# A change to a kernel

A Trainium2 kernel in Tile. Each change is traced through the code before it is run; then its result is given, and at the end why.

## The inputs

From the reference program:

~~~python
D_MODEL = 2048
BATCH = 1
SEQ = 256
DEPTH = 1
MEM_LEN = 256
NORM_EPS = 1e-6
D_FF = 5632
ATTN_HEADS = 16
ATTN_KV_HEADS = 4
ATTN_GROUP = ATTN_HEADS // ATTN_KV_HEADS
HEAD_DIM = 64
WINDOW = 128
BLOCK = 128
ATTN_WIDTH = ATTN_HEADS * HEAD_DIM
KV_WIDTH = ATTN_KV_HEADS * HEAD_DIM
RWKV_HEADS = 16
RWKV_HEAD_SIZE = 64
RWKV_WIDTH = RWKV_HEADS * RWKV_HEAD_SIZE
DECAY_RANK = 64
AAA_RANK = 64
GATE_RANK = 160
GN_EPS = 64e-5
RWKV_COLS = 3 * RWKV_WIDTH + DECAY_RANK + AAA_RANK + GATE_RANK
GATE_COLS = 2 * D_MODEL
IN_COLS = ATTN_WIDTH + 2 * KV_WIDTH + RWKV_COLS + GATE_COLS
CROSS_HEADS = 4
CROSS_HEAD_DIM = 128
CROSS_WIDTH = CROSS_HEADS * CROSS_HEAD_DIM
NEG_INF = -1e30
kernel_name = "hybrid_swa_sink_rwkv7_gated_macaron"
~~~

The reference program's inputs, by name, type and shape:

~~~text
x: float32 [1, 256, 2048]
mem: float32 [1, 256, 2048]
ffn1_norm: float32 [1, 2048]
ffn1_w_gate: float32 [1, 2048, 5632]
ffn1_w_up: float32 [1, 2048, 5632]
ffn1_w_down: float32 [1, 5632, 2048]
mix_norm: float32 [1, 2048]
w_in: float32 [1, 2048, 8992]
attn_sinks: float32 [1, 16]
rwkv_mu: float32 [1, 3360]
rwkv_w0: float32 [1, 1024]
rwkv_w2: float32 [1, 64, 1024]
rwkv_a0: float32 [1, 1024]
rwkv_a2: float32 [1, 64, 1024]
rwkv_g2: float32 [1, 160, 1024]
rwkv_k_k: float32 [1, 16, 64]
rwkv_k_a: float32 [1, 16, 64]
rwkv_r_k: float32 [1, 16, 64]
rwkv_ln_w: float32 [1, 1024]
rwkv_ln_b: float32 [1, 1024]
w_proj_attn: float32 [1, 1024, 2048]
w_proj_rwkv: float32 [1, 1024, 2048]
w_out: float32 [1, 2048, 2048]
cross_norm: float32 [1, 2048]
mem_norm: float32 [1, 2048]
w_cross_q: float32 [1, 2048, 512]
w_cross_kv: float32 [1, 2048, 1024]
w_cross_o: float32 [1, 512, 2048]
ffn2_norm: float32 [1, 2048]
ffn2_w_gate: float32 [1, 2048, 5632]
ffn2_w_up: float32 [1, 2048, 5632]
ffn2_w_down: float32 [1, 5632, 2048]
final_norm: float32 [2048]
~~~

## The kernel

This version passes the check below. Parts that the changes do not touch are left out, as marked.

~~~python
from contextlib import ExitStack, nullcontext
import concourse.bass as bass
import concourse.tile as tile
from concourse import mybir
from concourse._compat import with_exitstack
F32 = mybir.dt.float32
F32R = mybir.dt.float32r
AF = mybir.ActivationFunctionType
ALU = mybir.AluOpType
AX = mybir.AxisListType
PSUM = bass.MemoryType.PSUM
DRAM = bass.MemoryType.DRAM
P = 128
T = 256
D = 2048
DFF = 5632
KD = D // P
EPS = 1e-6
GN_EPS = 64e-5
NEG = -1e30
DECAY = 0.6065306597126334
ATTN_W, KV_W, RW = 1024, 256, 1024
C_RW = ATTN_W + 2 * KV_W
C_GATE = C_RW + 3360
KU = 2
UP, DOWN = 2.0**40, 2.0**-40
GROUPS = ((0, 4), (4, 4), (8, 3))
N4 = 23
AHEAD, LOADED = 2, 4
SEVEN, SEVEN_DOWN = (0, 2, 4), ((2, 4, 6), (2, 4))
class Act:
    def __init__(self, hi, lo, per):
        self.parts, self.per, self.done = (hi, lo), per, set()
    def at(self, part, c, n=None):
        t, i = self.parts[part][c // self.per], c % self.per
        return t[:, i, :] if n is None else t[:, i : i + n, :]
class Interleave:
    def __init__(self):
        self.groups, self.seen = {}, set()
    def group(self, name, limit):
        self.groups[name] = (limit, [])
    def spawn(self, name, steps):
        self.groups[name][1].append(steps)
    def tick(self):
        for limit, queue in self.groups.values():
            for steps in queue[:limit]:
                if next(steps, self) is self:
                    queue.remove(steps)
    def until(self, met):
        for _ in range(10000):
            if met():
                return
            self.tick()
        raise RuntimeError("nothing brings it about")
    def drain(self):
        self.until(lambda: not any(q for _, q in self.groups.values()))
# ... lines 57 to 70 left out
def weight_plan(a):
    w = {n: v[0] for n, v in a.items() if "_w_" in n or n.startswith("w_")}
    yield from feed_forward_plan(w["ffn1_w_gate"], w["ffn1_w_up"], w["ffn1_w_down"], False)
    yield None
    w_in = w["w_in"]
    cols = [0, 512, ATTN_W]
    for c in cols:
        yield w_in, 0, KD, c, 512
    yield w_in, 0, KD, C_RW + 3 * RW, 288
    for h in range(2):
        yield w_in, 0, KD, C_RW + RW + h * 512, 512
    for n in range(4):
        yield w_in, 0, KD, C_GATE + n * 512, 512
        yield w["w_proj_attn"], 0, 8, n * 512, 512
    for h in range(2):
        yield w_in, 0, KD, C_RW + h * 512, 512
        yield w_in, 0, KD, C_RW + 2 * RW + h * 512, 512
    for n in range(4):
        yield w_in, 0, KD, C_GATE + D + n * 512, 512
    for n in range(4):
        yield w["w_proj_rwkv"], 0, 8, n * 512, 512
    for n in range(4):
        yield w["w_out"], 0, KD, n * 512, 512
    yield w["w_cross_kv"], 0, KD, 0, 512
    yield w["w_cross_q"], 0, KD, 0, 512
    yield w["w_cross_kv"], 0, KD, 512, 512
    for n in range(4):
        yield w["w_cross_o"], 0, 4, n * 512, 512
    yield None
    yield from feed_forward_plan(w["ffn2_w_gate"], w["ffn2_w_up"], w["ffn2_w_down"], True)
@with_exitstack
def decoder_layer(ctx: ExitStack, tc: tile.TileContext, a: dict, out: bass.AP):
    nc = tc.nc
    act, dve, pool, pe = nc.scalar, nc.vector, nc.gpsimd, nc.tensor
    cpool = ctx.enter_context(tc.tile_pool(name="const", bufs=1))
    xtp = ctx.enter_context(tc.tile_pool(name="xt", bufs=1))
    wp = ctx.enter_context(tc.tile_pool(name="w", bufs=3))
    stat = ctx.enter_context(tc.tile_pool(name="stat", bufs=3))
    ps = ctx.enter_context(tc.tile_pool(name="ps", bufs=3, space=PSUM))
    dram = ctx.enter_context(tc.tile_pool(name="dram", bufs=1, space=DRAM))
    bg = Interleave()
    bg.group("const", 1)
    bg.group("feat", 1)
    bg.group("attn", 2)
    bg.group("ew", 1)
# ... lines 116 to 118 left out
    def f32(x):
        return x.bitcast(F32)
    def acc():
        return ps.tile([P, 512], F32, tag="acc", name="acc")
    def mm():
        return ps.tile([P, 512], F32, tag="mm", name="mm")
    def tr():
        return ps.tile([P, 512], F32, tag="tr", name="tr", bufs=2)
    def wait_for(name):
        while name not in bg.seen:
            yield
    def idle(n):
        for _ in range(n):
            yield
    ones = cpool.tile([P, P], F32, name="ones")
    pool.memset(ones[:], 1.0)
    idle_bank = mm()
    for _ in range(9):
        pe.matmul(idle_bank[:, :P], ones[:], ones[:], start=True, stop=True)
    def select(out, in_, pattern, op, fill, base, mult):
        pool.affine_select(
            out=out, in_=in_, pattern=pattern, compare_op=op, fill=fill, base=base,
            channel_multiplier=mult,
        )
    ident = cpool.tile([P, P], F32, name="ident")
    select(ident[:], ones[:], [[-1, P]], ALU.is_equal, 0.0, 0, 1)
    bdup = cpool.tile([P, 2, P], F32, name="bdup")[:, 0, :]
    center = cpool.tile([P, P], F32, name="center")
    def mixer_constants(sp):
        abias = sp.tile([P, 2, P], F32, name="abias")
        pool.memset(abias[:], 0.0)
        select(abias[:, 0, :], abias[:, 0, :], [[1, P]], ALU.is_gt, NEG, 0, -1)
        select(abias[:, 1, :], abias[:, 1, :], [[-1, P]], ALU.is_ge, NEG, 0, 1)
        ups = sp.tile([P, 2, P], F32, name="ups")[:, 0, :]
        pool.memset(ups, UP)
        mask3 = sp.tile([P, 3, P], F32, name="mask3")
        select(mask3[:, 0, :], ups, [[1, P]], ALU.is_gt, 0.0, 0, -1)
        select(mask3[:, 1, :], ups, [[1, P]], ALU.is_ge, 0.0, 0, -1)
        select(mask3[:, 2, :], ups, [[1, P]], ALU.is_ge, 0.0, 0, -1)
        mask_l = sp.tile([P, P], F32, name="mask_l")
        select(mask_l[:], ups, [[-1, P]], ALU.is_gt, 0.0, 0, 1)
        bdones = sp.tile([P, P], F32, name="bdones")
        bdmean = sp.tile([P, P], F32, name="bdmean")
        pool.memset(bdones[:], 0.0)
        pool.memset(bdmean[:], 0.0)
        pool.memset(bdup, 0.0)
        for e in range(2):
            q = slice(64 * e, 64 * e + 64)
            pool.memset(bdones[q, q], 1.0)
            pool.memset(bdmean[q, q], 1.0 / 64)
            pool.memset(bdup[q, q], UP)
        pool.tensor_tensor(center[:], ident[:], bdmean[:], ALU.subtract)
        keep = sp.tile([P, 2, P], F32, name="keep")
        pool.memset(keep[:], 1.0)
        pool.memset(keep[:, :, 0:1], 0.0)
        ones_r = []
        for v in (bdones, bdmean):
            r = sp.tile([P, P], F32R, name="ones_r" + str(len(ones_r)))
            act.copy(r[:], v[:])
            ones_r.append(r)
        return abias, mask3, mask_l, bdones, ones_r, keep
    sinks = cpool.tile([P, 16], F32, name="sinks")
    def row_vectors(rows, name, queue):
        n = len(rows)
        r = cpool.tile([n, P], F32, name=name + "_r")
        v = cpool.tile([P, n], F32, name=name)
        def fetch():
            at = 0
            while at < n:
                src, lo = rows[at]
                m = 1
                while at + m < n and rows[at + m][0] is src and rows[at + m][1] == lo + m * P:
                    m += 1
                queue.dma_start(
                    r[at : at + m, :], src[lo : lo + m * P].rearrange("(c p) -> c p", p=P)
                )
                at += m
        def fill():
            t = tr()
            pe.transpose(t[:, :n], r[:], ident[:n, :n])
            return act.copy(v[:], t[:, :n])
        return v, fetch, fill
    def flat(x):
        x = x[0]
        return x if len(x.shape) == 1 else x.rearrange("h d -> (h d)")
    def chunks(names, n):
        return [(v, c * P) for v in (flat(a[m]) for m in names) for c in range(n)]
# ... lines 206 to 218 left out
    nk_k = cpool.tile([P, 8], F32, name="nk_k")
    ok_a = cpool.tile([P, 8], F32, name="ok_a")
    def late_vectors():
        while "pow" not in at:
            yield
        with tc.issue_after(at["pow"].ins):
            pool.dma_start(sinks[:], a["attn_sinks"].broadcast_to([P, 16]))
            fetch_gains()
            fetch_rv()
        yield from idle(12)
        fill_gains()
        fill_rv()
        dve.tensor_scalar(nk_k[:], k_k, -1.0, None, ALU.mult)
        dve.tensor_scalar(ok_a[:], k_a, -1.0, 1.0, ALU.mult, ALU.add)
    gneps = cpool.tile([P, 1], F32, name="gneps")
    pool.memset(gneps[:], GN_EPS)
    nhalf = cpool.tile([P, 2], F32, name="nhalf")
    pool.memset(nhalf[:], -0.5)
    junk_t = cpool.tile([P, 512], mybir.dt.bfloat16, name="junk")
    plan, units, items, ends = [], [], [], []
    for entry in weight_plan(a):
        if entry is None:
            ends.append(len(units))
            continue
        plan.append(entry)
        w, k0, nk, c0, n = entry
        if not isinstance(w, tuple):
            for k in range(k0, k0 + nk, KU):
                items.append(((len(units),), False))
                units.append((w, k, c0, n))
            continue
        for k in range(k0, k0 + nk, 2 * KU):
            u = len(units)
            units += [(v, k + i, c, 512) for v, c in zip(w, c0) for i in (0, KU)]
            items += [((u + i, u + 2 + i), (k - k0) // KU + i in n) for i in range(2)]
    raws, parts = {}, {}
    at = {"item": 0, "product": 0, "pool": None}
    def load(u, pieces=None):
        if u >= len(units) or u in raws:
            return
        w, k, c0, n = units[u]
        wide = at["pool"] is not None and (u < ends[0] or u >= ends[1] + LOADED)
        m = 2 if wide else 1
        if wide:
            raw = at["pool"].tile([P, m * KU, n], F32, tag="raw2", name="raw2", bufs=4)
        else:
            raw = wp.tile([P, KU, n], F32, tag="raw", name="raw", bufs=4)
        for i in range(m):
            raws[u + i] = raw[:, i * KU : (i + 1) * KU, :]
        for i, queue in pieces or ((slice(0, m * KU), nc.sync),):
            rows = slice((k + i.start) * P, (k + i.stop) * P)
            queue.dma_start(raw[:, i], w[rows, c0 : c0 + n].rearrange("(a p) n -> p a n", p=P))
    def split_unit(u, rows=slice(0, KU)):
        n, raw = units[u][3], raws[u]
        hi = wp.tile([P, KU, n], F32R, tag="hi", name="hi")
        lo = wp.tile([P, KU, n], F32R, tag="lo", name="lo")
        for s in (slice(0, 1), slice(1, 2)) if u < AHEAD else (rows,):
            with tc.issue_after(first.ins) if u < AHEAD else nullcontext():
                at["hi"] = act.copy(hi[:, s], raw[:, s])
            at["lo"] = dve.tensor_tensor(lo[:, s], raw[:, s], f32(hi[:, s]), ALU.subtract)
        return hi, lo
    def two_parts(v, e):
        sp = at["pool"]
        hi = sp.tile([P, KU, 512], F32R, tag="thi" + e, name="thi")
        lo = sp.tile([P, KU, 512], F32R, tag="tlo" + e, name="tlo")
        act.copy(hi[:], v[:])
        dve.tensor_tensor(lo[:], v[:], f32(hi[:]), ALU.subtract)
        return hi, lo
    def divide(i):
        if i >= len(items) or i in parts:
            return
        which, seven = items[i]
        if len(which) == 1:
            parts[i] = split_unit(*which)
            return
        g, u = which
        if not seven:
            parts[i] = split_unit(g), split_unit(u)
            return
        rg, ru = raws[g], raws[u]
        t = [wp.tile([P, KU, 512], F32, tag="raw", name="raw", bufs=4) for _ in range(2)]
        dve.tensor_tensor(t[1][:, 0], ru[:, 0], rg[:, 0], ALU.subtract)
        dve.tensor_tensor(t[0][:, 0], ru[:, 1], ru[:, 0], ALU.subtract)
        dve.tensor_tensor(t[0][:, 1], ru[:, 1], t[1][:, 0], ALU.subtract)
        dve.tensor_tensor(t[1][:, 1], rg[:, 1], t[0][:, 1], ALU.subtract)
        a_ = two_parts(t[0], "a")
        parts[i] = split_unit(g), split_unit(u, slice(1, 2)), (a_, two_parts(t[1], "b"))
    def next_item():
        i = at["item"]
        at["item"] += 1
        u = items[i][0][0]
        for v in range(u, u + (2 * LOADED if at["pool"] is not None else LOADED)):
            load(v)
        divide(i)
        room = AHEAD
        for j in range(i + 1, min(i + 1 + AHEAD, len(items))):
            room -= len(items[j][0])
            if room < 0:
                break
            for v in items[j][0]:
                load(v)
            divide(j)
        return parts[i]
    def product(x: Act, w, skew=False):
        pw, _, nk, _, n = plan[at["product"]]
        assert pw.tensor is w.tensor
        at["product"] += 1
        o = [acc() for _ in range(2)]
        skewed = range(nk - AHEAD * KU - KU, nk, KU) if skew else range(nk, nk)
        for k in range(0, nk - KU * len(skewed), KU):
            bg.until(lambda: all(k + i in x.done for i in range(KU)))
            u = next_item()
            for t in range(2):
                multiply(o[t][:, :n], x, u, k, t, nk)
                bg.tick()
        last = [(k, next_item()) for k in skewed]
        for t in range(2):
            for k, u in last:
                multiply(o[t][:, :n], x, u, k, t, nk)
        return o
    def times(o, x, w, first, last, **how):
        (xh, xl), (hi, lo) = x, w
        pe.matmul(o, xh, hi, start=first, stop=False, **how)
        pe.matmul(o, xh, lo, start=False, stop=False, **how)
        pe.matmul(o, xl, hi, start=False, stop=last, **how)
    def multiply(o, x, u, k, t, nk):
        s = slice(t * P, (t + 1) * P)
        for i in range(KU):
            times(
                o, [x.at(p, k + i)[:, s] for p in range(2)], [w[:, i, :] for w in u],
                k + i == 0, k + i == nk - 1,
            )
    def combinations(sp, x: Act, seven, name, ready=lambda: True, early=True):
        pairs = [q for q in range(max(seven) + 1) if early or q in seven]
        n = 12 if not early else sum(4 if q in seven else 2 for q in pairs)
        parts = [sp.tile([P, n, P], F32R, tag=name + e, name=name + e) for e in ("hi", "lo")]
        c = {"parts": parts, "at": {}, "done": False, "seven": seven, "early": early}
        def work():
            o = 0
            while not ready():
                yield
            for q in pairs:
                while not {2 * q, 2 * q + 1} <= x.done:
                    yield
                t = wp.tile([P, KU, 512], F32, tag="raw", name="raw", bufs=4)
                v = t[:, 0].rearrange("p (k t n) -> p k t n", k=2, t=2)
                f = t[:, 1].rearrange("p (i n) -> p i n", i=4)
                with tc.issue_after(at["lo"].ins):
                    dve.tensor_tensor(
                        t[:, 0].rearrange("p (k n) -> p k n", k=2), f32(x.at(0, 2 * q, 2)),
                        f32(x.at(1, 2 * q, 2)), ALU.add,
                    )
                if q in seven:
                    n = 4
                    dve.tensor_tensor(f[:, 0], v[:, 0, 1], v[:, 1, 1], ALU.add)
                    dve.tensor_tensor(f[:, 1], f[:, 0], v[:, 0, 0], ALU.subtract)
                    dve.tensor_tensor(f[:, 2], v[:, 0, 0], v[:, 0, 1], ALU.subtract)
                    dve.tensor_tensor(f[:, 3], v[:, 1, 0], f[:, 1], ALU.subtract)
                else:
                    n = 2
                    dve.tensor_tensor(f[:, :2], v[:, :, 0], v[:, :, 1], ALU.subtract)
                yield
                s = slice(o, o + n)
                with tc.issue_after(at["hi"].ins):
                    act.copy(parts[0][:, s], f[:, :n])
                yield
                with tc.issue_after(at["lo"].ins):
                    dve.tensor_tensor(parts[1][:, s], f[:, :n], f32(parts[0][:, s]), ALU.subtract)
                c["at"][q] = o
                o += n
                yield
            c["done"] = True
        bg.spawn("mem", work())
        return c
    def product_pair(x: Act, c, w, first, middle, out):
        pw, _, nk, _, seven = plan[at["product"]]
        assert pw[0].tensor is w.tensor and set(seven) <= set(c["seven"])
        at["product"] += 1
        b, begun = {}, set()
        rings = {"p1": mm, "p3": mm, "p5": mm, "p2": acc, "p4": acc, "q": acc}
        def add(to, x_, w_, last=False):
            if to not in b:
                b[to] = rings.get(to, tr)()
            times(b[to][:], x_, w_, to not in begun, last, skip_group_check=True)
            begun.add(to)
        def of_x(t, k):
            bg.until(lambda: k in x.done)
            return [x.at(p, k)[:, t * P : (t + 1) * P] for p in range(2)]
        def of_c(q, i):
            return [p[:, c["at"][q] + i, :] for p in c["parts"]]
        def of_w(parts_, i):
            return [p[:, i, :] for p in parts_]
        for q in range(nk // KU):
            k = KU * q
            if q in seven:
                bg.until(lambda: c["done"] and (q > min(seven) or not bg.groups["feat"][1]))
                g, u, s = next_item()
                end = q == max(seven)
                ta, tb = s
                for i, (to, x_, w_) in enumerate((
                    ("p7", of_c(q, 2), of_w(ta, 0)), ("p6", of_c(q, 1), of_w(ta, 1)),
                    ("p1", of_x(0, k), of_w(g, 0)), ("p2", of_x(0, k + 1), of_w(g, 1)),
                    ("p3", of_c(q, 3), of_w(u, 1)), ("p4", of_x(1, k + 1), of_w(tb, 1)),
                    ("p5", of_c(q, 0), of_w(tb, 0)),
                )):
                    add(to, x_, w_, end and to in ("p1", "p5", "p6", "p7"))
                    if i % 2:
                        bg.tick()
                    if end and to == "p1":
                        first(b)
                if end:
                    middle(b)
                continue
            g, u = next_item()
            early, last = q < max(seven), q == nk // KU - 1
            for to, t, wt in (("p2", 0, g), ("p4", 1, g), ("p3", 0, u), ("p5", 1, u)):
                less = to == "p3" and early and c["early"]
                if to == "p5" and early and not c["early"]:
                    to = "q"
                for i in range(KU):
                    add(
                        to, of_c(q, i) if less else of_x(t, k + i), of_w(wt, i),
                        last and i == KU - 1,
                    )
                if last:
                    out(b, to)
                bg.tick()
    def sums_of(sp):
        return (sp.tile([P, 512], F32, tag="u", name="u", bufs=2) for _ in range(2))
    def gate_and_up(sp, x: Act, c, r, w):
        hb = sp.tile([P, 2, 512], F32, tag="hb", name="hb", bufs=2)
        u2, u3 = sums_of(sp)
        def first(b):
            act.copy(hb[:, 0], b["p1"][:])
        def middle(b):
            dve.tensor_tensor(u2[:], b["p6"][:], hb[:, 0], ALU.add)
            dve.tensor_tensor(u3[:], b["p7"][:], u2[:], ALU.add)
            dve.tensor_tensor(u2[:], b["p5"][:], u2[:], ALU.add)
            while c["next"]:
                bg.spawn("feat", c["next"].pop())
        def out(b, to):
            t = int(to in ("p4", "p5"))
            if to in ("p2", "p4"):
                dve.tensor_tensor(hb[:, t], b[to][:], u3[:] if t else hb[:, 0], ALU.add)
                act.activation(hb[:, t], hb[:, t], AF.Silu, scale=r[t])
            else:
                v = u3 if t else u2
                dve.tensor_tensor(v[:], b[to][:], v[:], ALU.add)
                dve.scalar_tensor_tensor(hb[:, t], v[:], r[t], hb[:, t], ALU.mult, ALU.mult)
        product_pair(x, c, w, first, middle, out)
        return hb
    def down(sp, h: Act, c, w, xs):
        u2, u3 = sums_of(sp)
        def half(x_, v):
            dve.scalar_tensor_tensor(x_, v, 0.5, x_, ALU.mult, ALU.add)
        def first(b):
            act.copy(u3[:], b["p1"][:])
            half(xs[0][0], b["p1"][:])
            half(xs[1][1], b["q"][:])
        def middle(b):
            dve.tensor_tensor(u2[:], b["p6"][:], u3[:], ALU.add)
            dve.tensor_tensor(u3[:], b["p7"][:], u2[:], ALU.add)
            dve.tensor_tensor(u2[:], b["p5"][:], u2[:], ALU.add)
            half(xs[1][0], u3[:])
            half(xs[1][1], u3[:])
            half(xs[0][1], u2[:])
        def out(b, to):
            half(xs[int(to in ("p4", "p5"))][int(to in ("p3", "p5"))], b[to][:])
        product_pair(h, c, w, first, middle, out)
    def feat(tok, cols):
        b = tr()
        for i, col in enumerate(cols):
            for t in range(2):
                o = (2 * i + t) * P
                pe.transpose(b[:, o : o + P], tok[:, t, col : col + P], ident[:])
        return b[:].rearrange("p (c t) -> p c t", c=2)
    def split(x: Act, c, n, src):
        act.copy(x.at(0, c, n), src)
        dve.tensor_tensor(x.at(1, c, n), src, f32(x.at(0, c, n)), ALU.subtract)
        x.done |= set(range(c, c + n))
    class Norm:
        def __init__(self, gain, x=None):
            self.gain = gain
            self.r = None
            self.ss = stat.tile([P, 2, 4], F32, tag="ss", name="ss")
            self.x = x or Act(
                [xtp.tile([P, KD, T], F32R, tag="xhi", name="xhi")],
                [xtp.tile([P, KD, T], F32R, tag="xlo", name="xlo")], KD,
            )
        def block(self, n, src):
            for h in range(2):
                b = feat(src, [2 * h * P, (2 * h + 1) * P])
                for j in range(2):
                    c = 4 * n + 2 * h + j
                    g = self.gain[:, c : c + 1]
                    last = act.activation(self.x.at(0, c), b[:, j, :], AF.Copy, scale=g)
                    dve.scalar_tensor_tensor(
                        self.x.at(1, c), b[:, j, :], g, f32(self.x.at(0, c)),
                        ALU.mult, ALU.subtract,
                    )
                    self.x.done.add(c)
                yield
            with tc.issue_after(last.ins):
                for t in range(2):
                    act.activation(
                        junk_t[:], src[:, t, :], AF.Square, accum_out=self.ss[:, t, n : n + 1]
                    )
            if n == 3:
                yield
                self.r = rstd(self.ss[:])
    def rstd(ss):
        n = ss.shape[1]
        m = stat.tile([P, n], F32, tag="ms", name="ms")
        dve.tensor_reduce(m[:], ss, AX.X, ALU.add)
        dve.tensor_scalar(m[:], m[:], 1.0 / D, EPS, ALU.mult, ALU.add)
        r = stat.tile([P, n], F32, tag="rs", name="rs")
        at["pow"] = pool.tensor_tensor(r[:], m[:], nhalf[:, :n], ALU.pow)
        return [r[:, t : t + 1] for t in range(n)]
    def feed_forward(sp, x, norm: Norm, wg, wu, wd, done, begin_last=lambda: None, last=False):
        if last:
# ... lines 539 to 543 left out
            ):
                sp.tile(shape, dt, tag=tag, name=tag, bufs=bufs)
# ... lines 546 to 550 left out
        for gi, (j0, nj) in enumerate(GROUPS):
            h = Act(
                [sp.tile([P, 16, T], F32R, tag="hhi", name="hhi")],
                [sp.tile([P, 16, T], F32R, tag="hlo", name="hlo")], 16,
            )
            ch = combinations(sp, h, SEVEN_DOWN[nj < 4], "d", early=False)
            def transposed(hb, c):
                for q in range(2):
                    split(h, c + 2 * q, 2, feat(hb, [2 * q * P, (2 * q + 1) * P]))
                    yield
            for j in range(j0, j0 + nj):
# ... lines 562 to 566 left out
                hb = sp.tile([P, 2, 512], F32, tag="hb", name="hb", bufs=2)
# ... lines 568 to 579 left out
            def col(t, n):
                return x[:, t, n * 512 : (n + 1) * 512]
            for n in (0, 2):
# ... lines 583 to 592 left out
                if end:
                    done(n)
                    done(n + 1)
    def blk(d, n):
        return d[:, n * 512 : (n + 1) * 512].rearrange("(t p) n -> p t n", p=P)
    W = {n: v[0] for n, v in a.items()}
    x1d = dram.tile([T, D], F32, name="x1d")
    x3d = dram.tile([T, D], F32, name="x3d")
    md = dram.tile([T, D], F32, name="md")
    grd = dram.tile([T, D], F32, name="grd")
    ld = dram.tile([P, 32, P], F32, name="ld")
    xd = dram.tile([4, 32, 32, 32], F32, name="xd")
    def aligned(sp):
        sp.tile([P, 16], F32, name="shift")
    with tc.tile_pool(name="f1", bufs=1, reuse_waits="tile") as sp:
        aligned(sp)
        at["pool"] = sp
        x = sp.tile([P, 2, D], F32, name="x")
        def col(n):
            return x[:, :, n * 512 : (n + 1) * 512]
# ... lines 613 to 620 left out
        for n in range(4):
            bg.spawn("feat", n1.block(n, col(n)))
        bg.spawn("const", late_vectors())
        hold = {}
        def done1(n):
            if n == 0:
                hold["n"] = Norm(g_mix)
            pool.dma_start(blk(x1d, n), col(n))
            bg.spawn("feat", hold["n"].block(n, col(n)))
        feed_forward(sp, x, n1, W["ffn1_w_gate"], W["ffn1_w_up"], W["ffn1_w_down"], done1)
        n2 = hold["n"]
        bg.drain()
        at["pool"] = None
    with tc.tile_pool(name="mx", bufs=1, reuse_waits="tile") as sp:
        aligned(sp)
        abias, mask3, mask_l, bdones, (bdones_r, bdmean), keep = mixer_constants(sp)
        def t4(name, shape=(P, 4, T), dt=F32):
            return sp.tile(list(shape), dt, tag="t4", name=name, bufs=N4)
        def act_tiles(name, n):
            return Act(
                [t4(name + "hi", dt=F32R) for _ in range(n)],
                [t4(name + "lo", dt=F32R) for _ in range(n)], 4,
            )
        def scaled(pb, r, n=512):
            s = t4("tok", (P, 2, 512))
            for t in range(2):
                act.activation(s[:, t, :n], pb[t][:, :n], AF.Copy, scale=r[t])
            return s
        C4 = [0, P, 2 * P, 3 * P]
        def halves_of(v, hi, lo):
            act.copy(hi, v)
            dve.tensor_tensor(lo, v, f32(hi), ALU.subtract)
            return hi, lo
        def head_sums(ones_, v):
            b = tr()
            for i in range(2):
                pe.matmul(b[:], ones_[:], v[i], start=i == 0, stop=i == 1)
            return b
        def to_features(tok, dst, name):
            for q in (0, 2):
                act.copy(dst[:, q : q + 2, :], feat(tok, C4[q : q + 2]))
                yield
            bg.seen.add(name)
# ... lines 664 to 684 left out
        def attend(kv, qb):
# ... lines 686 to 705 left out
            m = stat.tile([P, 4], F32, tag="m", name="m")
# ... lines 707 to 710 left out
            nm = stat.tile([P, 4], F32, tag="nm", name="nm")
            dve.tensor_scalar(nm[:], m[:], -1.0, None, ALU.mult)
            es = stat.tile([P, 4], F32, tag="es", name="es")
            dve.tensor_tensor(es[:].rearrange("p (e c) -> p e c", e=2), sk, m22, ALU.subtract)
            yield
            den = stat.tile([P, 4], F32, tag="den", name="den")
# ... lines 717 to 753 left out
        for kv in range(4):
            for qb in range(2):
                bg.spawn("attn", attend(kv, qb))
        def shifted(tok, cols, mus, outs, name):
            for q in range(0, len(cols), 2):
                n = len(cols[q : q + 2])
                b = feat(tok, cols[q : q + 2])
                p = sp.tile([P, 2, T + 1], F32, tag="p", name="p", bufs=2)
                pool.memset(p[:, :, 0:1], 0.0)
                act.copy(p[:, :n, 1:], b[:, :n])
                yield
                d = sp.tile([P, 2, T], F32, tag="d", name="d", bufs=2)
                pool.tensor_tensor(d[:, :n], p[:, :n, :T], p[:, :n, 1:], ALU.subtract)
                yield
                for i in range(n):
                    m = mu[:, mus[q + i] : mus[q + i] + 1]
                    dve.scalar_tensor_tensor(
                        outs[q + i], d[:, i, :], m, p[:, i, 1:], ALU.mult, ALU.add
                    )
            bg.seen.add(name)
        def columns(cols, n, mus, outs, name):
            tok = scaled(product(n2.x, W["w_in"]), n2.r, n)
            bg.spawn("feat", shifted(tok, cols, mus, outs, name))
        def columns4(tile_, m0, name):
            columns(C4, 512, [m0 + i for i in range(4)], [tile_[:, i, :] for i in range(4)], name)
        def halves(x):
            return x[:].rearrange("p c (b t) -> p (c b) t", b=2)
        xs = sp.tile([P, 3, T], F32, name="xs")
        xwa, xg = xs[:, 0, :], xs[:, 1:, :]
        columns(
            [0, P, 160], 288, [24, 25, 26], [xs[:, i, :] for i in range(3)], "small"
        )
        cs, ee, e0, aa, at_, bt, dec = [], [], [], [], [], [], []
        keep2 = keep[:].rearrange("p c t -> p (c t)")
        def decay_and_rate():
# ... lines 789 to 797 left out
            for h in range(2):
                cs.append(t4("cs"))
                aa.append(t4("aa"))
                for q in (0, 2):
                    b = [mm() for _ in range(2)]
# ... lines 803 to 817 left out
            for h in range(2):
# ... lines 819 to 825 left out
                mid = stat.tile([P, 8], F32, tag="mid", name="mid")
# ... lines 827 to 830 left out
                dec.append(stat.tile([P, 4], F32, tag="dec", name="dec"))
# ... lines 832 to 836 left out
                e0.append(stat.tile([P, 8], F32, tag="e0", name="e0"))
# ... lines 838 to 984 left out
        def inverse_blocks(h, c):
            x, r = t4("xb", (P, 8, P)), t4("rb", (P, 8, P))
            o = slice(h * 16 + c * 8, h * 16 + c * 8 + 8)
            pool.memset(x[:], 0.0)
            pool.memset(r[:], 0.0)
            for i in range(4):
                q = slice(32 * i, 32 * i + 32)
                pool.dma_start(x[q, :, q], xd[i, o].rearrange("h u t -> u h t"))
                if i:
                    pool.dma_start(r[q, :, : 32 * i], ld[q, o, : 32 * i])
            xb[h, c] = x, r
        rows = [slice(64 * e, 64 * e + 64) for e in range(2)]
        ek = dict(skip_group_check=True)
        yq = {}
        def small(name, tag="sm", bufs=6):
            return sp.tile([P, 2, P], F32, tag=tag, name=name, bufs=bufs)
        def masked(h, js, which):
            sides = ((aa[h], at_[h]), (aa[h], rt[h]), (bt[h], rt[h]))
            b = [tr() for _ in range(2)]
            for i, (m, c) in enumerate(which):
                cs_ = slice(c * P, (c + 1) * P)
                x1, x2 = sides[m]
                for k, j in enumerate(js):
                    o = (2 * i + k) * P
                    for e, r in enumerate(rows):
                        pe.matmul(
                            b[e][:, o : o + P], x1[r, j, cs_], x2[r, j, cs_], start=True, stop=True
                        )
            t = t4("mk", (P, 2, 4, P))
            mask = mask3[:, :2] if which[0][0] == 0 else mask3[:, 1:]
            for e in range(2):
                dve.tensor_tensor(
                    t[:, e].rearrange("p (m k) t -> p m k t", m=2),
                    b[e][:].rearrange("p (m k t) -> p m k t", m=2, k=2),
                    mask.unsqueeze(2).to_broadcast([P, 2, 2, P]), ALU.mult,
                )
            return t
        def pairs(h, q):
            yield from wait_for("inverse")
            yield from wait_for(f"ready{h}")
            js = (2 * q, 2 * q + 1)
            y = yq[h, q] = sp.tile([P, 2, T], F32, tag="yq", name="yq", bufs=3)
            if q == 0:
                for c in range(2):
                    inverse_blocks(h, c)
            yield from idle(4 + 4 * q)
            ah, bh, kh, rh = at_[h], bt[h], aa[h], rt[h]
            s0 = later = None
            for c in range(2):
                cs_ = slice(c * P, (c + 1) * P)
# ... lines 1035 to 1042 left out
                for k, j in enumerate(js):
# ... lines 1044 to 1048 left out
                    if c:
                        pe.matmul(
                            b[:, k * P : (k + 1) * P], ah[:, j, cs_], s0[:, k, :], start=False,
                            stop=True, **ek,
                        )
                u = small("u")
                act.copy(u[:], b[:, : 2 * P].rearrange("p (k f) -> p k f", k=2))
                b = tr()
                for k, j in enumerate(js):
                    for e in range(2):
                        o = (2 * k + e) * P
                        pe.matmul(
                            b[:, o : o + P], rr[:, 4 * e + j, :], x[:, 4 * e + j, :],
                            start=o == 0, stop=True, **ek,
                        )
                nt = sp.tile([P, 4, P], F32, tag="nt", name="nt", bufs=2)
                act.copy(nt[:], b[:].rearrange("p (k t) -> p k t", k=4))
                yield
                vb = mm()
                def stage(lhs, rhs, o, first, name):
                    for k in range(2):
                        for e, r in enumerate(rows):
                            pe.matmul(
                                vb[:, (o + k) * P : (o + k + 1) * P][:, r], lhs(k, e), rhs[:, k, r],
                                start=first and k + e == 0, stop=True, **ek,
                            )
                    s = small(name)
                    act.copy(
                        s[:], vb[:, o * P : (o + 2) * P].rearrange("p (k f) -> p k f", k=2)
                    )
                    return s
                v0 = stage(lambda k, e: x[:, 4 * e + js[k], :], u, 0, True, "v0")
                if c == 0:
                    b = mm()
                    for k, j in enumerate(js):
                        for i, z in enumerate((bh, kh)):
                            o = (2 * k + i) * P
                            pe.transpose(b[:, o : o + P], z[:, j, cs_], ident[:])
                    bk = sp.tile([P, 4, P], F32, tag="bk", name="bk", bufs=2)
                    act.copy(bk[:], b[:].rearrange("p (x f) -> p x f", x=4))
                yield
                v1 = stage(lambda k, e: nt[:, 2 * k + e, :], v0, 0, False, "v1")
                yield
                w = stage(lambda k, e: nt[:, 2 * k + e, :], v1, 2, False, "w")
                yield
                sa = stage(lambda k, e: nt[:, 2 * k + e, :], w, 0, False, "sa")
                yield
                if c == 0:
# ... lines 1097 to 1099 left out
                if c:
                    for k, j in enumerate(js):
                        pe.matmul(
                            b[:, k * P : (k + 1) * P], s0[:, k, :], rh[:, j, cs_], start=k == 0,
                            stop=False, **ek,
                        )
                for k in range(2):
# ... lines 1107 to 1132 left out
            for j in js:
                bg.seen.add(f"y{4 * h + j}")
        yr = Act([], [], 4)
        def finish(h, i):
            yield from wait_for(f"y{4 * h + 2 * i}")
            yield from wait_for(f"y{4 * h + 2 * i + 1}")
            if i == 0:
                yr.parts[0].append(t4("yrhi", dt=F32R))
                yr.parts[1].append(t4("yrlo", dt=F32R))
            f2 = slice((4 * h + 2 * i) * P, (4 * h + 2 * i + 2) * P)
            g2 = sp.tile([P, 2, 2 * P], F32, tag="yq", name="g2", bufs=3)
            pool.memset(g2[:96, 1, :], 0.0)
            pool.dma_start(g2[:, 0, :], W["rwkv_g2"][:P, f2])
            pool.dma_start(g2[96:, 1, :], W["rwkv_g2"][P:, f2])
            y = yq[h, i][:].rearrange("p c t -> p (c t)")
            sq = sp.tile([P, 2 * T], F32, tag="sq", name="sq", bufs=1)
            act.activation(sq[:], y, AF.Square)
            sp_ = t4("sp", (P, 2, 2 * T), dt=F32R)
            sp_ = halves_of(sq[:], sp_[:, 0], sp_[:, 1])
            yield from idle(2)
            b = head_sums(bdmean, sp_)
            act.activation(sq[:], b[:], AF.Sqrt, bias=gneps[:])
            yield
            dve.reciprocal(sq[:], sq[:])
            yield
            b = tr()
            for k in range(2):
                o = b[:, k * T : (k + 1) * T]
                for m in range(2):
                    pe.matmul(
                        o, g2[:, m, k * P : (k + 1) * P], xg[:, m, :], start=k + m == 0,
                        stop=m == 1, **ek,
                    )
            dve.tensor_tensor(y, y, sq[:], ALU.mult)
            for k in range(2):
                f = slice(4 * h + 2 * i + k, 4 * h + 2 * i + k + 1)
# ... lines 1169 to 1187 left out
        for n in range(4):
            pg = product(n2.x, W["w_in"])
            g = t4("gr", (P, 2, 512))
            for t in range(2):
                act.activation(g[:, t, :], pg[t][:], AF.Sigmoid, scale=n2.r[t])
            pool.dma_start(blk(grd, n), g[:])
        mt = act_tiles("mt", 4)
        def merged(m, n):
            yield from idle(4)
            for q in (0, 2):
                split(mt, 4 * n + q, 2, feat(m, C4[q : q + 2]))
                yield
        for n in range(4):
            g, m = t4("gl", (P, 2, 512)), t4("ml", (P, 2, 512))
            pool.dma_start(g[:], blk(grd, n))
            pool.dma_start(m[:], blk(md, n))
            pr = product(yr, W["w_proj_rwkv"])
            for t in range(2):
                dve.tensor_tensor(g[:, t, :], pr[t][:], g[:, t, :], ALU.mult)
                pool.tensor_tensor(m[:, t, :], g[:, t, :], m[:, t, :], ALU.add)
            bg.spawn("feat", merged(m, n))
        n3 = Norm(g_cross)
        nm_ = Norm(g_mem, act_tiles("me", 4))
        def memory():
            for n in range(4):
                s = t4("mem", (P, 2, 512))
                pool.dma_start(s[:], blk(W["mem"], n))
                yield from idle(3)
                yield from nm_.block(n, s)
        x2 = []
        for n in range(4):
            s = t4("x2", (P, 2, 512))
            x2.append(s)
            pool.dma_start(s[:], blk(x1d, n))
            po = product(mt, W["w_out"])
            for t in range(2):
                dve.tensor_tensor(s[:, t, :], po[t][:], s[:, t, :], ALU.add)
            bg.spawn("feat", n3.block(n, s))
            if n == 0:
                bg.spawn("mem", memory())
        km, vm, qc = t4("km"), t4("vm", (P, 2, 512)), t4("qc")
        bg.until(lambda: hasattr(nm_, "r"))
        tok = scaled(product(nm_.x, W["w_cross_kv"]), nm_.r)
        bg.spawn("feat", to_features(tok, km, "km"))
        tok = scaled(product(n3.x, W["w_cross_q"]), n3.r)
        bg.spawn("feat", to_features(tok, qc, "qc"))
        pt = [t4("ptm") for _ in range(2)]
        SC = 128.0**-0.5
        def look_up(t):
# ... lines 1237 to 1239 left out
            m = stat.tile([P, 4], F32, tag="m", name="m")
            nm = stat.tile([P, 4], F32, tag="nm", name="nm")
            den = stat.tile([P, 4], F32, tag="den", name="den")
# ... lines 1243 to 1294 left out
    with tc.tile_pool(name="f2", bufs=1, reuse_waits="tile") as sp:
        aligned(sp)
        at["pool"] = sp
        x = sp.tile([P, 2, D], F32, name="x")
        fins = []
        def fin(n):
            return fins[n // 2][:, n % 2]
        def gain():
            for n in range(4):
                if n % 2 == 0:
                    fins.append(wp.tile([P, KU, 512], F32, tag="raw", name="raw", bufs=4))
                cb = slice(n * 512, (n + 1) * 512)
                pool.dma_start(fin(n), a["final_norm"][cb].unsqueeze(0).broadcast_to([P, 512]))
                yield
        def reload():
            for n in range(4):
                cb = slice(n * 512, (n + 1) * 512)
                yield from idle(20)
                pool.dma_start(x[:, :, cb], blk(x3d, n))
        bg.spawn("const", reload())
        ss = stat.tile([P, 2, 4], F32, tag="ss", name="ss")
        def done2(n):
            for t in range(2):
                xs = x[:, t, n * 512 : (n + 1) * 512]
                act.activation(junk_t[:], xs, AF.Square, accum_out=ss[:, t, n : n + 1])
                if n < 3:
                    pool.tensor_tensor(xs, xs, fin(n), ALU.mult)
# ... lines 1322 to 1339 left out
_INS = [
# ... lines 1341 to 1346 left out
def kernel(**inputs):
# ... lines 1348 to 1353 left out
    for name in _INS:
        v = _np.ascontiguousarray(inputs[name])
        arrays[f"in_{name}_dram"] = v
        args[name] = nc.dram_tensor(
            f"in_{name}_dram", v.shape, mybir.dt.from_np(v.dtype), kind="ExternalInput"
        ).ap()
    out = nc.dram_tensor("out_0_dram", (1, T, D), F32, kind="ExternalOutput").ap()
# ... lines 1361 to 1365 left out
~~~

## The check

Each version is built for the chip and then run in the instruction-level simulator with its race detector on. The run must end, and the outputs must be finite and agree with the reference within bounds. A version can fail by a data race, a semaphore race, a deadlock, NaN or inf, wrong values, a read of memory that it has not written, or a refusal by the build. The simulator fills memory that was never written with NaN and refuses most reads of bytes that still belong to an earlier tile. Tile gives a tile its slot at its first write; tiles of one tag take their slots in the order in which the code first writes them, while other ready work may be reordered; a deadlock over slots is found when the kernel is built. The race detector takes semaphore waits and drains, with what follows from them, as order. Queue order serves between TensorE's matmuls and transposes, except in the row-tile case below; on another engine it does not order a compute instruction's write after an earlier compute instruction's read, whatever the distance. It also counts as data races, when nothing orders them, two engines on one PSUM bank and 32-partition quadrant, reads included; two matmuls from different row tiles of one tiling mode into one bank and quadrant; and two Pool instructions in which different Q7 cores both read or both write the same 16 partitions, the cores being counted from each operand's start partition. A wait on an engine's compute instruction covers its earlier compute instructions. Most reads of SBUF or PSUM bytes last written under another tensor's name are refused, padding included.

## Change 1, to the kernel above

~~~diff
--- before.py
+++ after.py
@@ -28,6 +28,7 @@
 N4 = 23
 AHEAD, LOADED = 2, 4
 SEVEN, SEVEN_DOWN = (0, 2, 4), ((2, 4, 6), (2, 4))
+SEVEN_OUT = (0, 2, 3)
 class Act:
     def __init__(self, hi, lo, per):
         self.parts, self.per, self.done = (hi, lo), per, set()
@@ -89,8 +90,8 @@
         yield w_in, 0, KD, C_GATE + D + n * 512, 512
     for n in range(4):
         yield w["w_proj_rwkv"], 0, 8, n * 512, 512
-    for n in range(4):
-        yield w["w_out"], 0, KD, n * 512, 512
+    for n in (0, 1024):
+        yield (w["w_out"], w["w_out"]), 0, KD, (n, n + 512), SEVEN_OUT
     yield w["w_cross_kv"], 0, KD, 0, 512
     yield w["w_cross_q"], 0, KD, 0, 512
     yield w["w_cross_kv"], 0, KD, 512, 512
@@ -247,12 +248,20 @@
                 items.append(((len(units),), False))
                 units.append((w, k, c0, n))
             continue
+        if len(ends) == 1:
+            for q in range(nk // KU):
+                items.append(((len(units), len(units) + 1), q in n))
+                units += [(v, k0 + KU * q, c, 512) for v, c in zip(w, c0)]
+            continue
         for k in range(k0, k0 + nk, 2 * KU):
             u = len(units)
             units += [(v, k + i, c, 512) for v, c in zip(w, c0) for i in (0, KU)]
             items += [((u + i, u + 2 + i), (k - k0) // KU + i in n) for i in range(2)]
     raws, parts = {}, {}
-    at = {"item": 0, "product": 0, "pool": None}
+    at = {"item": 0, "product": 0, "pool": None, "sevens": False}
+    def sums():
+        return wp.tile([P, KU, 512], F32, tag="raw", name="raw", bufs=4)
+    at["sums"] = sums
     def load(u, pieces=None):
         if u >= len(units) or u in raws:
             return
@@ -278,7 +287,7 @@
             at["lo"] = dve.tensor_tensor(lo[:, s], raw[:, s], f32(hi[:, s]), ALU.subtract)
         return hi, lo
     def two_parts(v, e):
-        sp = at["pool"]
+        sp = at["pool"] or at["parts"]
         hi = sp.tile([P, KU, 512], F32R, tag="thi" + e, name="thi")
         lo = sp.tile([P, KU, 512], F32R, tag="tlo" + e, name="tlo")
         act.copy(hi[:], v[:])
@@ -296,7 +305,7 @@
             parts[i] = split_unit(g), split_unit(u)
             return
         rg, ru = raws[g], raws[u]
-        t = [wp.tile([P, KU, 512], F32, tag="raw", name="raw", bufs=4) for _ in range(2)]
+        t = [at["sums"]() for _ in range(2)]
         dve.tensor_tensor(t[1][:, 0], ru[:, 0], rg[:, 0], ALU.subtract)
         dve.tensor_tensor(t[0][:, 0], ru[:, 1], ru[:, 0], ALU.subtract)
         dve.tensor_tensor(t[0][:, 1], ru[:, 1], t[1][:, 0], ALU.subtract)
@@ -360,7 +369,7 @@
             for q in pairs:
                 while not {2 * q, 2 * q + 1} <= x.done:
                     yield
-                t = wp.tile([P, KU, 512], F32, tag="raw", name="raw", bufs=4)
+                t = at["sums"]()
                 v = t[:, 0].rearrange("p (k t n) -> p k t n", k=2, t=2)
                 f = t[:, 1].rearrange("p (i n) -> p i n", i=4)
                 with tc.issue_after(at["lo"].ins):
@@ -412,6 +421,7 @@
             k = KU * q
             if q in seven:
                 bg.until(lambda: c["done"] and (q > min(seven) or not bg.groups["feat"][1]))
+                at["sevens"] = True
                 g, u, s = next_item()
                 end = q == max(seven)
                 ta, tb = s
@@ -428,6 +438,7 @@
                         first(b)
                 if end:
                     middle(b)
+                    at["sevens"] = False
                 continue
             g, u = next_item()
             early, last = q < max(seven), q == nk // KU - 1
@@ -467,10 +478,10 @@
                 dve.scalar_tensor_tensor(hb[:, t], v[:], r[t], hb[:, t], ALU.mult, ALU.mult)
         product_pair(x, c, w, first, middle, out)
         return hb
-    def down(sp, h: Act, c, w, xs):
+    def down(sp, h: Act, c, w, xs, factor=0.5):
         u2, u3 = sums_of(sp)
         def half(x_, v):
-            dve.scalar_tensor_tensor(x_, v, 0.5, x_, ALU.mult, ALU.add)
+            dve.scalar_tensor_tensor(x_, v, factor, x_, ALU.mult, ALU.add)
         def first(b):
             act.copy(u3[:], b["p1"][:])
             half(xs[0][0], b["p1"][:])
@@ -482,6 +493,8 @@
             half(xs[1][0], u3[:])
             half(xs[1][1], u3[:])
             half(xs[0][1], u2[:])
+            while c.get("next"):
+                bg.spawn("feat", c["next"].pop(0))
         def out(b, to):
             half(xs[int(to in ("p4", "p5"))][int(to in ("p3", "p5"))], b[to][:])
         product_pair(h, c, w, first, middle, out)
@@ -636,6 +649,9 @@
         abias, mask3, mask_l, bdones, (bdones_r, bdmean), keep = mixer_constants(sp)
         def t4(name, shape=(P, 4, T), dt=F32):
             return sp.tile(list(shape), dt, tag="t4", name=name, bufs=N4)
+        chains = ExitStack()
+        rp = chains.enter_context(tc.tile_pool(name="rk", bufs=1, reuse_waits="tile"))
+        at["sums"] = lambda: t4("sums", (P, KU, 512))
         def act_tiles(name, n):
             return Act(
                 [t4(name + "hi", dt=F32R) for _ in range(n)],
@@ -758,11 +774,11 @@
             for q in range(0, len(cols), 2):
                 n = len(cols[q : q + 2])
                 b = feat(tok, cols[q : q + 2])
-                p = sp.tile([P, 2, T + 1], F32, tag="p", name="p", bufs=2)
+                p = rp.tile([P, 2, T + 1], F32, tag="p", name="p", bufs=2)
                 pool.memset(p[:, :, 0:1], 0.0)
                 act.copy(p[:, :n, 1:], b[:, :n])
                 yield
-                d = sp.tile([P, 2, T], F32, tag="d", name="d", bufs=2)
+                d = rp.tile([P, 2, T], F32, tag="d", name="d", bufs=2)
                 pool.tensor_tensor(d[:, :n], p[:, :n, :T], p[:, :n, 1:], ALU.subtract)
                 yield
                 for i in range(n):
@@ -778,7 +794,7 @@
             columns(C4, 512, [m0 + i for i in range(4)], [tile_[:, i, :] for i in range(4)], name)
         def halves(x):
             return x[:].rearrange("p c (b t) -> p (c b) t", b=2)
-        xs = sp.tile([P, 3, T], F32, name="xs")
+        xs = rp.tile([P, 3, T], F32, name="xs")
         xwa, xg = xs[:, 0, :], xs[:, 1:, :]
         columns(
             [0, P, 160], 288, [24, 25, 26], [xs[:, i, :] for i in range(3)], "small"
@@ -997,7 +1013,7 @@
         ek = dict(skip_group_check=True)
         yq = {}
         def small(name, tag="sm", bufs=6):
-            return sp.tile([P, 2, P], F32, tag=tag, name=name, bufs=bufs)
+            return rp.tile([P, 2, P], F32, tag=tag, name=name, bufs=bufs)
         def masked(h, js, which):
             sides = ((aa[h], at_[h]), (aa[h], rt[h]), (bt[h], rt[h]))
             b = [tr() for _ in range(2)]
@@ -1023,7 +1039,7 @@
             yield from wait_for("inverse")
             yield from wait_for(f"ready{h}")
             js = (2 * q, 2 * q + 1)
-            y = yq[h, q] = sp.tile([P, 2, T], F32, tag="yq", name="yq", bufs=3)
+            y = yq[h, q] = rp.tile([P, 2, T], F32, tag="yq", name="yq", bufs=3)
             if q == 0:
                 for c in range(2):
                     inverse_blocks(h, c)
@@ -1061,7 +1077,7 @@
                             b[:, o : o + P], rr[:, 4 * e + j, :], x[:, 4 * e + j, :],
                             start=o == 0, stop=True, **ek,
                         )
-                nt = sp.tile([P, 4, P], F32, tag="nt", name="nt", bufs=2)
+                nt = rp.tile([P, 4, P], F32, tag="nt", name="nt", bufs=2)
                 act.copy(nt[:], b[:].rearrange("p (k t) -> p k t", k=4))
                 yield
                 vb = mm()
@@ -1084,7 +1100,7 @@
                         for i, z in enumerate((bh, kh)):
                             o = (2 * k + i) * P
                             pe.transpose(b[:, o : o + P], z[:, j, cs_], ident[:])
-                    bk = sp.tile([P, 4, P], F32, tag="bk", name="bk", bufs=2)
+                    bk = rp.tile([P, 4, P], F32, tag="bk", name="bk", bufs=2)
                     act.copy(bk[:], b[:].rearrange("p (x f) -> p x f", x=4))
                 yield
                 v1 = stage(lambda k, e: nt[:, 2 * k + e, :], v0, 0, False, "v1")
@@ -1140,12 +1156,12 @@
                 yr.parts[0].append(t4("yrhi", dt=F32R))
                 yr.parts[1].append(t4("yrlo", dt=F32R))
             f2 = slice((4 * h + 2 * i) * P, (4 * h + 2 * i + 2) * P)
-            g2 = sp.tile([P, 2, 2 * P], F32, tag="yq", name="g2", bufs=3)
+            g2 = rp.tile([P, 2, 2 * P], F32, tag="yq", name="g2", bufs=3)
             pool.memset(g2[:96, 1, :], 0.0)
             pool.dma_start(g2[:, 0, :], W["rwkv_g2"][:P, f2])
             pool.dma_start(g2[96:, 1, :], W["rwkv_g2"][P:, f2])
             y = yq[h, i][:].rearrange("p c t -> p (c t)")
-            sq = sp.tile([P, 2 * T], F32, tag="sq", name="sq", bufs=1)
+            sq = rp.tile([P, 2 * T], F32, tag="sq", name="sq", bufs=1)
             act.activation(sq[:], y, AF.Square)
             sp_ = t4("sp", (P, 2, 2 * T), dt=F32R)
             sp_ = halves_of(sq[:], sp_[:, 0], sp_[:, 1])
@@ -1205,7 +1221,17 @@
             for t in range(2):
                 dve.tensor_tensor(g[:, t, :], pr[t][:], g[:, t, :], ALU.mult)
                 pool.tensor_tensor(m[:, t, :], g[:, t, :], m[:, t, :], ALU.add)
-            bg.spawn("feat", merged(m, n))
+            if n == 0:
+                bg.until(lambda: not any(bg.groups[e][1] for e in ("chain", "norm", "ew")))
+                chains.close()
+                op = chains.enter_context(tc.tile_pool(name="out", bufs=1, reuse_waits="tile"))
+                at["parts"] = op
+                cm = combinations(op, mt, SEVEN_OUT, "c", early=False)
+                cm["next"] = []
+            if n < 3:
+                bg.spawn("feat", merged(m, n))
+            else:
+                cm["next"].append(merged(m, n))
         n3 = Norm(g_cross)
         nm_ = Norm(g_mem, act_tiles("me", 4))
         def memory():
@@ -1213,18 +1239,25 @@
                 s = t4("mem", (P, 2, 512))
                 pool.dma_start(s[:], blk(W["mem"], n))
                 yield from idle(3)
-                yield from nm_.block(n, s)
+                for _ in nm_.block(n, s):
+                    yield
+                    while at["sevens"]:
+                        yield
         x2 = []
-        for n in range(4):
-            s = t4("x2", (P, 2, 512))
-            x2.append(s)
-            pool.dma_start(s[:], blk(x1d, n))
-            po = product(mt, W["w_out"])
-            for t in range(2):
-                dve.tensor_tensor(s[:, t, :], po[t][:], s[:, t, :], ALU.add)
-            bg.spawn("feat", n3.block(n, s))
+        for n in (0, 2):
+            for m in (n, n + 1):
+                s = t4("x2", (P, 2, 512))
+                x2.append(s)
+                pool.dma_start(s[:], blk(x1d, m))
             if n == 0:
                 bg.spawn("mem", memory())
+            down(op, mt, cm, W["w_out"], [[x2[n + i][:, t, :] for i in range(2)] for t in range(2)], 1.0)
+            if n == 0:
+                cm["next"] += [n3.block(m, x2[m]) for m in range(2)]
+        for m in (2, 3):
+            bg.spawn("feat", n3.block(m, x2[m]))
+        chains.close()
+        at["sums"] = sums
         km, vm, qc = t4("km"), t4("vm", (P, 2, 512)), t4("qc")
         bg.until(lambda: hasattr(nm_, "r"))
         tok = scaled(product(nm_.x, W["w_cross_kv"]), nm_.r)
~~~

### Trace

1. The diff, hunk by hunk.
- `SEVEN_OUT = (0, 2, 3)`; `weight_plan` yields two paired `w_out` entries, columns (0, 512) and (1024, 1536).
- New branch `len(ends) == 1`: per q one item of two adjacent units.
- `sums()` and `at["sums"]`: tag `raw` outside the mixer, tag `t4` inside it.
- `two_parts` falls back to `at["parts"]` (tags `thia`, `tloa`, `thib`, `tlob`).
- `divide` and `combinations` take scratch from `at["sums"]`.
- `product_pair` sets and clears `at["sevens"]`.
- `down` gains `factor` and spawns `c["next"]` in `middle`.
- Pool `rk` takes `p`, `d`, `xs`, `sm`, `yq`, `nt`, `bk`, `sq`.
- At `n == 0` of the `w_proj_rwkv` loop `rk` closes, pool `out` opens, `cm` is made; `merged(m, 3)` is deferred.
- `memory()` pauses while `at["sevens"]`.
- The `w_out` loop becomes two `down` calls; `chains.close()`; `at["sums"]` restored.

2. Plan. `len(ends) == 1` holds between the two `yield None`; only `w_out` is a tuple there. Item q holds unit 2q (rows 256q.., columns c0[0]) and unit 2q+1 (same rows, c0[1]). `wide` is false because `at["pool"]` is None. `room = AHEAD` = 2 admits one pair item ahead. The last `w_proj_rwkv` item therefore divides item q=0, which needs `at["parts"]`; it was set at `n == 0`. The unit count stays 4×8 = 2×16 = 32.

3. Arithmetic. With A11 = x(t0,k), A12 = x(t0,k+1), A21 = x(t1,k), A22 = x(t1,k+1), g0, g1, u0, u1 the weight rows: `p1` = A11·g0, `p2` = A12·g1, `p6` = (A21+A22−A11)(u1−u0+g0), `p7` = (A11−A21)(u1−u0), `p5` = (A21+A22)(u0−g0). `xs[0][0]` gets p1+p2, which is C11. `xs[0][1]` gets p1+p6+p5+p3, `xs[1][0]` gets p1+p6+p7+p4, `xs[1][1]` gets p1+p6+p7+p5+q. `xs[t][i]` is `x2[n+i][:, t]`, column block n+i, matching c0. q=1 is the one early plain pair, so bank `q` exists when `first` reads it. `cm` needs 3×4 = 12 slots and has `n = 12`. The sevens read chunks 0,1,4,5,6,7, from `merged` 0 and 1. Factor 1.0 gives the plain residual add.

4. `merged(m, 3)` deferred. Chunks 12 to 15 are first read at q=6 through `of_x`, which waits `k in x.done`. The generator is spawned in `middle` at q=3 of the first call, so the wait is met. Its tile `m` stays live until then, one more `t4` slot.

5. PSUM banks. In `down`: `mm` holds p1, p3, p5; `acc` holds p2, p4, q; `tr` (2 slots) holds p7 and p6 from q=0 until `middle` reads them. Could a third `tr()` be first written in that window, ahead of p7's last matmul on TensorE? That could be a slot cycle. The users of `tr` are `merged`, `n3.block` and `nm_.block`, all through `feat`.
- q=0 waits `c["done"]` and an empty `feat` queue, so `merged` 0 to 2 are finished.
- `merged(m,3)` and `n3.block(0,1)` are spawned inside `middle`, after the reads of p6 and p7.
- `memory()` is step 6.

6. `memory()` across call one. It is spawned before `down`, in group `mem`, behind `work()`. The limit of `mem` is in the lines left out. `work()` was spawned at `n == 0`, with three products of ticks left; it needs `merged` 1, spawned with two products (16 ticks) left, so it is done or nearly done. `bg.until` at q=0 ticks while `merged(m,2)` runs: 4 idle ticks, 2 splits, 1 to finish. In those 7 ticks `sevens` is False, and `memory()` does the DMA, `idle(3)`, and starts block 0: h=0, h=1, then the squares. Each `feat` is written and read inside one step, so those `tr` tiles precede p7 and are complete.

7. Is the pause tested before every `feat`? In `for _ in nm_.block(n, s): yield; while at["sevens"]: yield` the test follows each yield, before the next step of the same block. The first step of a block is not guarded: after `idle(3)` the `for` calls `block` at once, and that runs `feat` h=0. So the phase matters. Counting ticks with `memory()` active from tick 1: tick 1 DMA and idle yield 1, ticks 2 and 3 idle, tick 4 h=0, tick 5 h=1, tick 6 squares of block 0, the loop ends, DMA of block 1 and idle yield 1, tick 7 idle yield 2. `merged(m,2)`: ticks 1 to 4 idle, tick 5 split q=0, tick 6 split q=2, tick 7 ends and leaves the queue. No tick lies between its spawn and this `until`. So the `until` returns after tick 7, with `memory()` inside `idle(3)` of block 1.

8. q=0 of call one. `at["sevens"] = True`. i=0 writes p7 (`tr` slot), i=1 writes p6 (second slot), tick 8: idle yield 3. i=3, tick 9: `idle` ends, `nm_.block(1, s)` runs `feat` h=0 unguarded: `b = tr()` and four `pe.transpose`. Both `tr` slots are held by p7 and p6, whose release needs `middle` at q=3, after their matmuls at q=2 and q=3, which follow in the code. If `work()` still held a `mem` limit of 1 for part of the 7 ticks, the phase shifts: a start in ticks 5 to 7 puts block 0's first `feat` in ticks 8 to 10, also in the window; a start in ticks 2 to 4 leaves it paused mid-block, in the clear. By step 6 `work()` is finished: 9 steps, chunk 4 to 7 ready about 6 ticks into the 16.

9. Is that a cycle? Tiles of one tag are first written in code order: p7, p6, then `b`. `b` waits for a release. The later matmuls into p7 do not depend on `b`, and other ready work may be reordered, so TensorE can run q=1 to q=3 first. What could tie them: `b`'s readers, `act.activation` into `me` and the VectorE low part, are needed by nothing in `down`. Later `tr` tiles follow `b` in order, and come after `middle`. The `me` tiles are tag `t4`: `mehi[1]` is created before the `x2` tiles and the `sums` tiles for q=2 and q=3, and first written by `b`'s reader. In code order of first writes, the `sums` tiles of `divide` for q=2 (during q=1's `next_item`) and q=3 come after `mehi[1]` and `melo[1]`. So: `sums` for q=2 wait behind `mehi[1]`'s first write; that waits on `b`; `b` waits for p7 or p6 to be released; their release needs the q=2 matmuls with `ta`, made by `two_parts(t[0])` from those `sums`. The cycle closes through `at["sums"] = lambda: t4(...)`.

10. The rest, briefly. Closing `rk` follows an `until` on `chain`, `norm`, `ew`; later uses of its tiles lie in left-out lines (finish, pairs). Pool `out` needs 2×6 KiB + 2×2 KiB + 4×4 KiB = 32 KiB; the SBUF total cannot be formed. New VectorE operands take at most one PSUM input each. `cm["parts"]` is written by `work()` before `c["done"]`.

11. Weighing. Values and indices hold. The unguarded first `feat` of a block lands while p6 and p7 hold both `tr` slots, and the shared `t4` order turns it into a slot cycle, which should be found at build. The tick count rests on partly unseen group settings. A space refusal is possible but unshown. The forecast is a deadlock.

Verdict before the run: it deadlocks (chance of passing: 30 in 100).

### Result

The version deadlocked.

~~~text
DeadlockException: Deadlock detected!
Tile tr_11173 (needed by I-11174, InstMatmult from kernel.py::506) is waiting for a slot of tag 'tr' (without tag= or offset=, a tile's tag is its name) of pool 'ps' (bufs=2); all of that tag's slots are held by tr_11111, tr_11115.
Tile hi_11298 (needed by I-11300, InstTensorCopy from kernel.py::286) is waiting for a slot of tag 'hi' (without tag= or offset=, a tile's tag is its name) of pool 'w' (bufs=3); all of that tag's slots are held by hi_11252, hi_11256, hi_11294.
Tile raw_11341 (needed by I-11342, InstDMACopy from kernel.py::279) is waiting for a slot of tag 'raw' (without tag= or offset=, a tile's tag is its name) of pool 'w' (bufs=4); all of that tag's slots are held by raw_11201, raw_11203, raw_11292, raw_11339.
If the tiles on a line above must be live at the same time, raise bufs= for their tag or give some of them another tag.
  line 1394, in kernel: with _tile.TileContext(nc) as tc:
~~~

## Trying a fix

Steps 7 and 9 found it: `tr_11173`, line 506, fits `memory()`'s unguarded first `feat` of a block; `tr_11111` and `tr_11115` fit p7 and p6. The `hi_11298` and `raw_11341` waits follow. The pause must be tested before that first step too.

~~~diff
--- before.py
+++ after.py
@@ -1240,4 +1240,6 @@
                 pool.dma_start(s[:], blk(W["mem"], n))
                 yield from idle(3)
+                while at["sevens"]:
+                    yield
                 for _ in nm_.block(n, s):
                     yield
~~~

With the added test no step of `nm_.block` runs between p7's first write and `middle`, and the other `feat` users are spawned after it. The pause pushes `memory()` later, perhaps into call two, where `mt` 8, `me` 8, `x2` 4, one `mem` and two `sums` tiles make exactly 23 `t4` slots. A race or refusal hidden by the deadlock remains possible. Chance of passing: 73 in 100.

The patched version passed the check.

The run confirms that no `tr` cycle, race, refusal or wrong value is left under the check; the patched version was not run on a chip. The patch cures the fault for the check. It gives up the overlap of a block's first `feat` with the seven-product window. The forecast's "the other `feat` users are spawned after it" is false for `merged` 0 to 2: they are spawned earlier and have finished before p7's first write.

## Why change 1 failed

The deciding rule is the check's: tiles of one tag are first written in code order. The first `feat` of block 0 waits for a `tr` slot, so `mehi[0]`, which is written from it, is not written. The `sums` for q=3 have the same tag `t4` and come later in the code, so they wait as well. The last matmuls into p6 and p7, at q=3, need those `sums`, and without them neither bank is released. The messages name no `t4` tile: that link is read from the code. Before the change `memory()` ran beside `product`, which keeps its results in `acc` and holds no `tr` bank across a tick, and the `w_out` items were single units, for which `divide` made no scratch.

On a chip. The build stops while the instructions are being ordered, so no program exists and nothing reaches a chip.

The trace in hindsight. Step 7's unguarded first `feat` and step 9's `t4` link decided it, but the tick count was wrong.
- Steps 6 and 7: "No tick lies between its spawn and this `until`" is false. The n=3 product gives 8 ticks and `merged` needs 7, so the `until` ticks 0 times, not 7.
- Step 8: "i=3, tick 9 … `nm_.block(1, s)`" is false. It is block 0, on the fourth tick, in q=1. "a start in ticks 2 to 4 leaves it paused mid-block" is false for tick 2 even by the trace's own count: block 0 would end on tick 7, and block 1's unguarded `feat` would fall on tick 10, inside q=0.
- Step 9: "`sums` for q=2 wait behind `mehi[1]`" is false. q=2's were written earlier, and q=3's wait behind `mehi[0]`.

Step 6 rested on the unseen `mem` limit, step 10 on left-out lines. The patched version keeps the same pools and passed, which settles the space doubt.

To carry over. When a background generator is paused while long-lived tiles hold every slot of a tag it also allocates, check that the pause test precedes each allocating step, the first of each block included, or that nothing which the release of those slots needs waits behind that step. A full tag alone only delays; here the shared tag `t4` made the delay a cycle. Count the ticks from the spawn, including those inside intervening products.
